# A change to a kernel

A Trainium2 kernel in raw Bass. Each change is traced through the code before it is run; then its result is given, and at the end why.

## The inputs

From the reference program:

~~~python
D_MODEL = 1024
BATCH = 1
SEQ = 256
DEPTH = 2
DEC_BATCH = 8
DEC_SEQ = 4
PAST_LEN = 2048
PAGE_SIZE = 128
N_MIXERS = 2
N_GLA_LAYERS = (DEPTH + 1) // 2
N_MLSTM_LAYERS = DEPTH // 2
N_DENSE_LAYERS = (DEPTH + 1) // 2
N_MOE_LAYERS = DEPTH // 2
QK_W = D_MODEL // 2
V_W = D_MODEL
GLA_HEADS = 4
GLA_DK = QK_W // GLA_HEADS
GLA_DV = V_W // GLA_HEADS
GLA_RANK = 16
GLA_TAU = 16.0
GLA_IN = 2 * QK_W + 2 * V_W + GLA_RANK
MLSTM_HEADS = 8
MLSTM_DK = QK_W // MLSTM_HEADS
MLSTM_DV = V_W // MLSTM_HEADS
GATE_CAP = 15.0
FORGET_BIAS = 3.0
MLSTM_IN = 2 * QK_W + 2 * V_W + 2 * MLSTM_HEADS
CHUNK = 64
D_FF = 2816
N_EXPERTS = 8
TOP_K = 2
D_FF_EXPERT = 3584
EPS = 1e-6
F32 = jnp.float32
kernel_name = 'gla_mlstm_hybrid_moe_decode_step'
~~~

The reference program's inputs, by name, type and shape:

~~~text
x_prompt: float32 [1, 256, 1024]
x_sample: float32 [8, 4, 1024]
state_gla_S: float32 [1, 8, 4, 128, 256]
state_mlstm_C: float32 [1, 8, 8, 64, 128]
state_mlstm_n: float32 [1, 8, 8, 64]
state_mlstm_m: float32 [1, 8, 8]
norm_mix: float32 [2, 1024]
norm_ffn: float32 [2, 1024]
norm_final: float32 [1024]
gla_w_in: float32 [1, 1024, 3088]
gla_w_a2: float32 [1, 16, 512]
gla_b_a: float32 [1, 512]
gla_g_norm: float32 [1, 4, 256]
gla_w_out: float32 [1, 1024, 1024]
mlstm_w_in: float32 [1, 1024, 3088]
mlstm_b_gate: float32 [1, 16]
mlstm_g_norm: float32 [1, 8, 128]
mlstm_w_out: float32 [1, 1024, 1024]
ffn_w_gu: float32 [1, 1024, 5632]
ffn_w_down: float32 [1, 2816, 1024]
moe_w_router: float32 [1, 1024, 8]
moe_b_router: float32 [1, 8]
moe_w_gu: float32 [1, 8, 1024, 7168]
moe_w_down: float32 [1, 8, 3584, 1024]
~~~

## The kernel

This version passes the check below. Parts that the changes do not touch are left out, as marked.

~~~python
from contextlib import ExitStack
import concourse.bass as bass
from concourse import mybir
F32 = mybir.dt.float32
F32R = mybir.dt.float32r
I32 = mybir.dt.int32
U32 = mybir.dt.uint32
ALU = mybir.AluOpType
ACT = mybir.ActivationFunctionType
AX_X = mybir.AxisListType.X
P = 128
D = 1024
# ... lines 13 to 15 left out
T = NP_ + NSM
L = 128
NC = NP_ // L
TT = 3
TS = [(0, P), (P, P), (NP_, NSM)]
# ... lines 21 to 30 left out
CAP = 96
# ... lines 32 to 34 left out
COLS = SLOT // KT
# ... lines 36 to 57 left out
def bank_plan():
    uses, turns = {}, [0] * 8
    def use(name, bank):
        uses[name] = (bank, turns[bank])
        turns[bank] += 1
    use("par", 7)
    for kt in range(KT):
        use(f"x{kt}", kt)
    for layer in range(2):
# ... lines 67 to 75 left out
        if layer == 0:
            pj("lr")
            pj("k0")
            for m in range(4):
                use(f"L0z{m}", 4 + m)
        else:
            pj("g")
            pj("k0")
# ... lines 84 to 127 left out
        for tt in range(2):
# ... lines 129 to 151 left out
        else:
            use("L1in0", 0)
            for p in range(NB):
                use(f"L1us{p}", (6, 7, 1, 2)[p % 4])
            use("L1r4", 0)
            use("L1r5", 3)
            use("L1ns", 5)
            use("L1r6", 6)
            for h in range(MH):
                if h == 4:
                    use("L1r7", 7)
                use(f"L1nb{h}", (0, 5, 1, 2)[h % 4])
            for m in range(8):
                use(f"L1w{m}", 3 + m % 5)
        if layer == 0:
            use("Fss", 3)
            for f in range(FFT):
                base = 0 if (f % 2 == 0) else 4
                use(f"Fg{f}", base)
                use(f"Fu{f}", base + 1)
            for m in range(8):
                use(f"Fw{m}", [2, 3, 6, 7][m % 4])
    use("Mlog", 2)
    for kt in range(KT):
        use(f"Mx{kt}", kt % 2)
    use("Mrank", 0)
    use("Mga0", 1)
    use("Mga1", 3)
    use("Mgt", 7)
    return uses, turns
GB, UB, YB, TB, MB = (0, 1), (2, 3), (4, 5), 6, 7
LAST = ((GB[0], 0), (GB[1], 0), (UB[0], 0), (UB[1], 0), (TB, 0), (MB, 1))
GAB = (GB[1], UB[1])
GATE_ROW = 32
LOW_ROW = 32
LOOP_TURNS = {0: 4, 1: 4, 2: 4, 3: 4, 4: 1, 5: 1, 6: STEPS, 7: 1}
ROWS = T + CAP
MANY = 4096
def trunk_kernel(nc, ins, outs):
    uses, static_turns = bank_plan()
    (y_p, y_s, S_p, C_p, n_p, m_p, S_s, C_s, n_s, m_s) = outs
    h_rows = nc.dram_tensor("h_rows", [ROWS, D], F32, kind="Internal").ap()
    x_rows = nc.dram_tensor("x_rows", [ROWS, D], F32, kind="Internal").ap()
    with ExitStack() as ctx:
        def sb(name, shape, dt=F32):
            return ctx.enter_context(nc.sbuf_tensor(name, shape, dt))
        def sem(name):
            return ctx.enter_context(nc.semaphore(name))
        with nc.sbuf_tensor("ring", [P, RING * SLOT], F32) as ring:
            pass
        ring_lo = sb("ring_lo", [P, RING * SLOT], F32R)
        xT = sb("xT", [P, KT, T])
        with nc.sbuf_tensor("hT_split", [P, KT * T], F32R) as hT_split:
            pass
        hT = sb("hT", [P, KT, T])
        rbc = sb("rbc", [P, 2, T])
        psum = [ctx.enter_context(nc.psum_tensor(f"bank{b}", [P, 512], F32)) for b in range(8)]
        ident = sb("ident", [P, P])
        ones = sb("ones", [P, P])
        before = sb("before", [P, P])
# ... lines 212 to 214 left out
        going = sb("going", [P, T])
# ... lines 216 to 287 left out
        k0 = area(1152, 4, T)
# ... lines 289 to 346 left out
        def es(name, shape, dt=F32):
            return expert_mem.enter_context(nc.sbuf_tensor(name, shape, dt))
        w_hi = es("w_hi", [P, SPLIT, SLOT], F32R)
        w_lo = es("w_lo", [P, SPLIT, SLOT], F32R)
        xg_hi = es("xg_hi", [P, KT, CAP], F32R)
        xg_lo = es("xg_lo", [P, KT, CAP], F32R)
# ... lines 353 to 357 left out
        h_tok = es("h_tok", [P, TT, D])
# ... lines 359 to 365 left out
        sel = es("sel", [P, TT, CAP])
# ... lines 367 to 393 left out
        hi_ready = sem("hi_ready")
# ... lines 395 to 398 left out
        v_chain = sem("v_chain")
# ... lines 400 to 429 left out
        weight_parts_ready = sem("weight_parts_ready")
        og_ready = sem("og_ready")
        thi_ready = sem("thi_ready")
        tlo_ready = sem("tlo_ready")
        gatehi_ready = sem("gatehi_ready")
        gatelo_ready = sem("gatelo_ready")
        gatelo_first = sem("gatelo_first")
        ohi_ready = sem("ohi_ready")
        olo_ready = sem("olo_ready")
        outhi_ready = sem("outhi_ready")
        outlo_ready = sem("outlo_ready")
        tanh_ready = sem("tanh_ready")
        fabs_ready = sem("fabs_ready")
        fln_ready = sem("fln_ready")
        mexpo_ready = sem("mexpo_ready")
        mexp_ready = sem("mexp_ready")
        q_half = sem("q_half")
        dmp_ready = sem("dmp_ready")
        dexp_ready = sem("dexp_ready")
        qw_ready = sem("qw_ready")
        norm_ready = sem("norm_ready")
        n_new_ready = sem("n_new_ready")
        prompt_S_stored = sem("prompt_S_stored")
        prompt_C_stored = sem("prompt_C_stored")
# ... lines 454 to 459 stand in the diff
        hg_ready = sem("hg_ready")
        h_scaled = sem("h_scaled")
        rsq_ready = sem("rsq_ready")
        rmean_ready = sem("rmean_ready")
        rinv_ready = sem("rinv_ready")
        r_ready = sem("r_ready")
        gates_ready = sem("gates_ready")
        items_ready = sem("items_ready")
        pick_ready = sem("pick_ready")
        logit_ready = sem("logit_ready")
        prob_ready = sem("prob_ready")
        chosen_ready = sem("chosen_ready")
        table_ready = sem("table_ready")
        sel_ready = sem("sel_ready")
        ye_hi_ready = sem("ye_hi_ready")
        tok_ready = sem("tok_ready")
        row_taken = sem("row_taken")
        marked = sem("marked")
        g_chain = sem("g_chain")
        rows_zero = sem("rows_zero")
        rows_stored = sem("rows_stored")
        scattered = sem("scattered")
        gathered = sem("gathered")
        last_ready = sem("last_ready")
# ... lines 484 to 507 left out
        def full(name):
            b, k = uses[name]
            return bank_full[b], k + 1
        def copied(name):
            b, k = uses[name]
# ... lines 513 to 515 left out
        def loop_before(b, k, i):
            return bank_free[b], i * LOOP_TURNS[b] + (static_turns[b] + k)
# ... lines 518 to 542 left out
        QUARTER = SLOT // 4
# ... lines 544 to 588 left out
        def turned_hi(ac, nth, i):
            ac.wait_ge(*loop_full(TB, nth, i))
            ac.activation(aT_hi[nth % 2], psum[TB][:, 0:4 * CAP].rearrange("p (f c) -> p f c", f=4), ACT.Copy).then_inc(hi_ready, 1)
        block = ctx.enter_context(nc.Block())
        @block.sync
        def _(sp):
# ... lines 595 to 660 left out
            for n in range(2 * (TT - 1)):
                tt, half = divmod(n + 2, 2)
                t0, m = TS[tt]
                cols = slice(half * 512, (half + 1) * 512)
                dst = y_p[0, t0:t0 + m, cols] if tt < 2 else y_s.rearrange("b t d -> (b t) d")[:, cols]
                sp.wait_ge(out_ready, n + 1)
                sp.dma_start(dst, x_acc[0:m, tt, cols]).then_inc(out_stored, 16)
        @block.gpsimd
        def _(gp):
# ... lines 670 to 679 left out
            c(gp.memset(ones[:, :], 1.0))
# ... lines 681 to 695 left out
            c(gp.memset(going[:, :], 1.0))
            c(gp.memset(going[:, 0:NP_:L], 0.0))
            c(gp.memset(going[:, NP_:T:NS], 0.0))
# ... lines 699 to 721 left out
            def normed_low(l):
                gp.wait_ge(*full(("L0lr", "L1g")[l]))
                for kt in range(KT):
                    gp.wait_ge(thi_ready, KT * l + kt + 1)
                    gp.tensor_tensor(th_lo[kt], hT[:, kt, :], th_hi[kt].bitcast(F32), ALU.subtract).then_inc(tlo_ready, 1)
                raw, hi, lo = gate_parts(l, 0)
                gp.wait_ge(gatehi_ready, 4 * l + 1)
                gp.tensor_tensor(lo, raw, hi.bitcast(F32), ALU.subtract).then_inc(gatelo_first, 1)
# ... lines 730 to 825 left out
            gp.memset(h_tok[:, 2, :], 0.0).then_inc(tok_cleared, 1)
# ... lines 827 to 839 left out
            gp.wait_ge(h_scaled, TT)
            token_rows(h_rows, h_tok, rows_stored)
# ... lines 842 to 853 left out
            gp.tensor_tensor(cand_v[:, 1:1 + TT, :, :], pos3[:, :, 0:NE].unsqueeze(2).broadcast_to([P, TT, 2, NE]),
                             cand_skip[:, :, :].unsqueeze(1).broadcast_to([P, TT, 2, NE]), ALU.subtract)
# ... lines 856 to 864 left out
            last_sum(pos3[:, :, NE:NE + MORE], slice(1, 1 + TT))
            last_sum(gate3[:, :, NE:NE + MORE], slice(1 + TT, n_values))
# ... lines 867 to 871 left out
            with gp.Fori(0, n_items) as i:
                gp.wait_ge(*loop_before(MB, 0, i))
# ... lines 874 to 879 left out
                gp.wait_ge(*loop_before(MB, 1, i))
# ... lines 881 to 889 left out
        def _(pe):
            taken = [0]
            def begin(name):
                b, k = uses[name]
                if k:
                    pe.wait_ge(bank_free[b], k)
                return psum[b]
            def end(mm, name):
                mm.then_inc(bank_full[uses[name][0]], 1)
            pe.wait_ge(const_ready, N_FIRST)
            bk = begin("x0")
            for n in range(11):
                pe.matmul(bk[:, 0:P], ones[:, :], ident[:, :], start=True, stop=True)
# ... lines 903 to 912 left out
            def norm_of_sum(i, name):
                bk = begin(name)
                pe.wait_ge(sq_added, (KT - 1) * i)
                end(pe.matmul(bk[:, 0:T], ones[:, :], hT[:, 0, :], start=True, stop=True), name)
                normed[0] = i // 2
            def norm(i, name):
                bk = begin(name)
                for kt in range(KT):
                    pe.wait_ge(sq_ready, KT * i + kt + 1)
                    mm = pe.matmul(bk[:, 0:T], ones[:, :], hT[:, kt, :], start=(kt == 0), stop=(kt == KT - 1))
# ... lines 923 to 931 left out
            def three(out, w_hi_, w_lo_, x_hi, x_lo, first, last):
                pe.matmul(out, w_hi_, x_hi, start=first, stop=False, skip_group_check=True)
                pe.matmul(out, w_hi_, x_lo, start=False, stop=False, skip_group_check=True)
                return pe.matmul(out, w_lo_, x_hi, start=False, stop=last, skip_group_check=True)
# ... lines 936 to 943 left out
            def first_tile():
# ... lines 945 to 948 left out
                for kt in range(KT):
                    pe.wait_ge(qhi_first, kt // 2 + 1)
                    pe.wait_ge(hlo_ready, kt + 1)
                    pe.matmul(bk[:, 0:T], hi[:, kt, 0:P], mh_hi[:, kt, :], start=(kt == 0), stop=False, skip_group_check=True)
                    pe.matmul(bk[:, 0:T], hi[:, kt, 0:P], mh_lo[:, kt, :], start=False, stop=False, skip_group_check=True)
                sums = begin("L0ss")
                for q in range(4):
                    pe.wait_ge(qlo_first, q + 1)
                    for kt in (2 * q, 2 * q + 1):
                        mm = pe.matmul(bk[:, 0:T], lo[:, kt, 0:P], mh_hi[:, kt, :], start=False, stop=(kt == KT - 1), skip_group_check=True)
                    for kt in (2 * q, 2 * q + 1):
                        pe.wait_ge(sq_ready, kt + 1)
                        sq = pe.matmul(sums[:, 0:T], ones[:, :], hT[:, kt, :], start=(kt == 0), stop=(kt == KT - 1))
# ... lines 962 to 965 left out
            def qk_tile(l, which, m):
# ... lines 967 to 971 left out
                o = slice(m % 2 * P, (m % 2 + 1) * P)
# ... lines 973 to 1000 left out
            def r_tile(l, m):
# ... lines 1002 to 1014 left out
                o = slice(m % 2 * P, (m % 2 + 1) * P)
# ... lines 1016 to 1022 left out
            def out_product(bk, hi, lo, l, a, kt):
                o = slice(a * P, (a + 1) * P)
                return three(bk[:, 0:T], hi[:, kt, o], lo[:, kt, o], o_hi[l][:, kt, :], o_lo[l][:, kt, :], kt == 0, kt == KT - 1)
            def out_proj(l):
                hi, lo = out_weights(l, 0)
                banks = [psum[uses[f"L{l}w{m}"][0]] for m in range(2)]
# ... lines 1029 to 1047 left out
            def token_tile(kt):
# ... lines 1049 to 1056 left out
                bk = psum[uses["Mlog"][0]]
                for tt, (t0, n) in enumerate(TS):
                    mm = pe.matmul(bk[0:n, tt * NE:(tt + 1) * NE], xT[:, kt, t0:t0 + n], w_rt[:, kt, :],
                                   start=(kt == 0 and tt == 0), stop=(kt == KT - 1), skip_group_check=True)
# ... lines 1061 to 1092 left out
            for tt, (t0, n) in enumerate(TS):
# ... lines 1094 to 1096 left out
                for h in range(GH):
                    mm = pe.matmul(bk[0:n, h * n:(h + 1) * n], k0[:, h, t0:t0 + n], q0[:, h, t0:t0 + n], start=True, stop=True)
# ... lines 1099 to 1121 left out
            def update_sample1(p):
                pe.wait_ge(kb_ready, NB + p + 1)
                bk = begin(f"L1us{p}")
                for g in range(MH):
                    mm = pe.matmul(bk[:, g // 2 * MDV:(g // 2 + 1) * MDV], kb1[:, p % 2, g * P:(g + 1) * P],
                                   v3_all[:, g * MDV:(g + 1) * MDV], start=(g == 0), stop=(g == MH - 1), skip_group_check=True)
                end(mm, f"L1us{p}")
            def own_part(tt, n, scores, names, done=False):
                per = 8 // len(names)
                for half, name in enumerate(names):
                    bk = begin(name)
                    for m in range(per):
                        g = per * half + m
                        mm = pe.matmul(bk[:, m * n:(m + 1) * n], v_tok[0:n, tt, g * P:(g + 1) * P], scores(g),
                                       start=(m == 0), stop=done, skip_group_check=True)
# ... lines 1137 to 1139 left out
            def state_part(l, c, state, query):
                pe.wait_ge(*copied(f"{l}up{c - 1}a"))
                pe.wait_ge(*copied(f"{l}up{c - 1}b"))
                for half, x in enumerate("ab"):
                    name = f"{l}o{c}{x}"
                    bk = psum[uses[name][0]]
                    for m in range(4):
                        g = 4 * half + m
                        mm = pe.matmul(bk[:, m * L:(m + 1) * L], state(g), query(g), start=False, stop=True, skip_group_check=True)
# ... lines 1149 to 1168 left out
            for b in range(NB):
                pe.wait_ge(S_loaded[b], 16)
                for h in range(GH):
                    mm = pe.matmul(inter[h * NSM:(h + 1) * NSM, 0:GDV], qm0[:, b, h, :], Ss[b][:, h, :],
                                   start=(b == 0), stop=(b == NB - 1), skip_group_check=True)
# ... lines 1174 to 1179 left out
            by_half_head = psum[uses["L0o2"][0]][:, 0:8 * NSM].rearrange("p (h a t) -> p a h t", h=GH, a=2)
            for a in range(2):
                mm = pe.matmul(by_half_head[:, a], o_tok0[:, a * P:(a + 1) * P], ident[:, :],
                               start=False, stop=True, skip_group_check=True)
# ... lines 1184 to 1207 left out
            for c in range(FBLK):
                for x in "gu":
                    hi, lo = split_weights(1, KT)
                    for m in range(2):
                        name = f"F{x}{2 * c + m}"
                        bk = begin(name)
                        for kt in range(KT):
                            if c == 0 and x == "g" and m == 0:
                                pe.wait_ge(hlo_ready, KT + kt + 1)
                            o = slice(m * P, (m + 1) * P)
# ... lines 1218 to 1223 left out
            for c in range(D // COLS):
                banks = [begin(f"Fw{2 * c + m}") for m in range(2)]
                for g, (f0, k) in enumerate(DG):
                    hi, lo = split_weights(1, k)
                    for m in range(2):
                        o = slice(m * P, (m + 1) * P)
# ... lines 1230 to 1293 left out
            def norm_steps(js):
                bk = psum[uses["L1nu"][0]]
                w = NC + NB
                for j in js:
                    for c in range(NC):
                        pe.matmul(bk[:, j * w + c:j * w + c + 1], kz[:, c, j * P:(j + 1) * P], ones[:, 0:1], start=True, stop=True)
# ... lines 1300 to 1330 left out
            den = psum[uses["L1den"][0]]
            def den_own(tt, t0, n, Pm):
                for g in range(MH):
                    pe.matmul(den[0:MH, t0:t0 + n], head_col[0:n, g, :], Pm[:, g, :], start=(tt == 0 and g == 0),
                              stop=False, skip_group_check=True)
            def inter1():
                pe.wait_ge(norm_ready, 1)
                for g in range(MH):
                    pe.matmul(den[0:MH, L:2 * L], n_cols[:, 1, g, :], qwz[:, g, L:2 * L],
                              start=False, stop=True, skip_group_check=True)
# ... lines 1341 to 1358 left out
            def own_samples():
# ... lines 1360 to 1363 left out
                for g in range(MH):
                    mm = pe.matmul(den[0:MH, NP_:T], head_col[:, g, :], qn[:, g, :], start=False, stop=True, skip_group_check=True)
# ... lines 1366 to 1374 left out
            for b in range(NB):
                pe.wait_ge(S_loaded[b], 16 + 32)
                for j in range(4):
                    r = j % 2 * 2 * NSM
                    mm = pe.matmul(inter[r:r + 2 * NSM, j // 2 * MDV:(j // 2 + 1) * MDV], qm1[:, b, 2 * j:2 * j + 2, :], Cs[b][:, j, :],
                                   start=(b == 0 and j < 2), stop=(b == NB - 1), skip_group_check=True)
# ... lines 1381 to 1386 left out
            for a in range(2):
                mm = pe.matmul(psum[uses["L1o2"][0]][:, a * P:(a + 1) * P], o_tok1[:, a * P:(a + 1) * P],
                               ident[:, :], start=False, stop=True, skip_group_check=True)
# ... lines 1390 to 1394 left out
            bk = begin("L1ns")
            for g in range(MH):
                pe.wait_ge(osq_ready, GH + g + 1)
                mm = pe.matmul(bk[0:MH, 0:T], head_col[:, g, :], sq1[:, g, :], start=(g == 0), stop=(g == 7))
            end(mm, "L1ns")
            update_sample1(7)
            r_tile("L1", 6)
            pe.wait_ge(f_ready, 2)
            for h in range(MH):
                norm_row("L1", h)
                if h == 3:
                    r_tile("L1", 7)
            out_proj(1)
            for m in out_tiles(1):
                for kt in token_after[m]:
                    token_tile(kt)
            bk = begin("Mga1")
            for n in range(11):
                pe.matmul(bk[:, 0:T], ones[:, :], going[:, :], start=True, stop=True)
            pe.wait_ge(chosen_ready, 1)
            bk = begin("Mrank")
            pe.matmul(bk[:, 0:TT * NE], before[:, :], chosen[:, :, :], start=True, stop=False, skip_group_check=True)
            for s in range(TT):
                n = TT - s
                mm = pe.matmul(bk[:, (s + 1) * NE:(TT + 1) * NE].rearrange("p (a e) -> p a e", a=n), ones[:, :],
# ... lines 1420 to 1437 stand in the diff
                for tt in range(TT):
                    mm = pe.matmul(out[0:CAP, 0:2], sel[:, tt, :], gate_token[:, tt, :], start=(tt == 0), stop=(tt == TT - 1))
                return mm
            pe.wait_ge(gates_ready, 1)
            end(item_rows(begin("Mgt")), "Mgt")
            pe.wait_ge(items_ready, 1)
            n_items = pe.value_load(tab_i[0:1, 15:16], min_val=NE, max_val=NE + MORE)
            gather(1)
            def scatter(n, i):
                half, tt = divmod(n, TT)
                b, k = LAST[n]
                pe.wait_ge(ye_lo_ready, half + 1)
                pe.wait_ge(*loop_before(b, k, i))
                cols = slice(half * 512, (half + 1) * 512)
                pe.matmul(psum[b][:, :], selT[:, tt * P:(tt + 1) * P], ye_hi[:, cols], start=True, stop=False, skip_group_check=True)
                pe.matmul(psum[b][:, :], selT[:, tt * P:(tt + 1) * P], ye_lo[:, cols], start=False, stop=True,
                          skip_group_check=True).then_inc(bank_full[b], 1)
            def output_read(i):
                for b in YB:
                    pe.wait_ge(bank_free[b], i + (static_turns[b] + 1))
            pe.wait_ge(pad_zero, 2)
            with pe.Fori(0, n_items) as i:
                def parts(kind, nth, x):
                    at = expert_at[kind, nth, x]
                    pe.wait_ge(wlo_ready, i * PER + (at + 1))
                    k = 2 if kind == "d" else HALF
                    return [w.rearrange("p (k n) -> p k n", k=k) for w in (w_hi[:, at % SPLIT, :], w_lo[:, (at + 1) % SPLIT, :])]
                def project(kind, nth):
                    b = (GB if kind == "g" else UB)[nth % 2]
                    pe.wait_ge(*loop_before(b, nth // 2, i))
                    for x in range(2):
                        if kind == "g" and nth == 0:
                            pe.wait_ge(*loop_before(GAB[x], 0, i))
                        hi, lo = parts(kind, nth, x)
                        for m in range(HALF):
                            kt = x * HALF + m
                            mm = three(psum[b][0:CAP, :], xg_hi[:, kt, :], xg_lo[:, kt, :], hi[:, m, :], lo[:, m, :],
                                       kt == 0, kt == KT - 1)
                        mm.then_inc(*((split_used, 1) if x == 0 else (bank_full[b], 1)))
                def turn_act(nth):
                    pe.wait_ge(*loop_before(UB[nth % 2], nth // 2 + 1, i))
                    pe.wait_ge(*loop_before(TB, nth, i))
                    for f in range(4):
                        mm = pe.transpose(psum[TB][:, f * CAP:(f + 1) * CAP], act[:, f * P:(f + 1) * P], ident[0:CAP, 0:CAP])
                    mm.then_inc(bank_full[TB], 1)
                def down(nth, xs=(0, 1)):
                    pe.wait_ge(*loop_before(TB, nth + 1, i))
                    if nth == 0:
                        output_read(i)
                    for x in xs:
                        hi, lo = parts("d", nth, x)
                        for half in range(2):
                            c = slice(half * 512, (half + 1) * 512)
                            for m in range(2):
                                f = 2 * x + m
                                end_ = nth == STEPS - 1 and f == 3
                                mm = three(psum[YB[half]][0:CAP, :], aT_hi[nth % 2][:, f, :], aT_lo[nth % 2][:, f, :], hi[:, m, c], lo[:, m, c],
                                           nth == 0 and f == 0, end_)
                            if end_:
                                mm.then_inc(bank_full[YB[half]], 1)
                        if not end_:
                            mm.then_inc(split_used, 1)
                def next_tokens(i):
                    pe.wait_ge(gathered, i * 16 + 16)
                    for half in range(2):
                        b = GAB[half]
                        pe.wait_ge(*loop_before(b, 3, i))
                        for m in range(4):
                            kt = 4 * half + m
                            mm = pe.transpose(psum[b][:, m * CAP:(m + 1) * CAP], xg_tok[:, kt * P:(kt + 1) * P], ident[0:CAP, 0:CAP])
# ... lines 1508 to 1510 left out
                for nth in range(1, STEPS):
                    project("g", nth)
                    turn_act(nth - 1)
                    if nth == 3:
                        pe.wait_ge(sel_ready, i + 1)
                        pe.wait_ge(*loop_before(MB, 0, i))
                        item_rows(psum[MB]).then_inc(bank_full[MB], 1)
# ... lines 1518 to 1526 left out
            pe.wait_ge(*loop_before(MB, 0, n_items))
            for tt in range(TT):
                mm = pe.transpose(psum[MB][0:CAP, tt * P:(tt + 1) * P], sel[:, tt, :], ident[:, :])
            mm.then_inc(bank_full[MB], 1)
            pe.wait_ge(*loop_before(MB, 1, n_items))
# ... lines 1532 to 1534 left out
        def _(ac):
            chain = [0]
            def step(ins_):
                chain[0] += 1
                ins_.then_inc(a_chain, 1)
                ac.wait_ge(a_chain, chain[0])
            def take(name):
                b, k = uses[name]
                ac.wait_ge(bank_full[b], k + 1)
                return psum[b]
            def free(ins_, name):
                ins_.then_inc(bank_free[uses[name][0]], 1)
# ... lines 1547 to 1620 left out
            def values(l, after):
                for s in range(D // COLS):
                    cols = slice(s * COLS, (s + 1) * COLS)
                    for tt in range(2):
                        name = f"{l}v{s}{tt}"
                        free(ac.activation(v_tok[:, tt, cols], take(name)[:, 0:COLS], ACT.Copy), name)
                    bk = take(f"{l}v{s}2")
                    ac.activation(v_tok[0:NSM, 2, cols], bk[0:NSM, 0:COLS], ACT.Copy)
                    ac.activation(v3[:, cols], bk[0:STACK, 0:COLS], ACT.Copy).then_inc(v3hi_ready, 1)
# ... lines 1630 to 1645 left out
            def gate(l, m, func):
                free(ac.activation(gate_r[:, m, :], take(f"{l}r{m}")[:, 0:T], func, bias=zero), f"{l}r{m}")
            def output(l, o, tt):
                if tt < 2:
                    for half, x in enumerate("ab"):
                        name = f"{l}o{tt}{x}"
                        free(ac.activation(o[:, 4 * half:4 * half + 4, tt * P:(tt + 1) * P],
                                           take(name)[:, :].rearrange("p (g t) -> p g t", g=4), ACT.Copy), name)
                else:
                    name = l + "o2"
                    free(ac.activation(o[:, :, NP_:T], take(name)[:, 0:8 * NSM].rearrange("p (g t) -> p g t", g=8), ACT.Copy), name)
            def first_quarter(q):
                raw, hi, _ = split_parts(0, 0)
                cols = slice(q * QUARTER, (q + 1) * QUARTER)
                ac.wait_ge(slot_loaded[0], 16)
                ac.activation(hi[:, cols], raw[:, cols], ACT.Copy).then_inc(qhi_first, 1)
# ... lines 1662 to 1668 left out
            for kt in range(KT):
# ... lines 1670 to 1673 left out
                ac.activation(hT[:, kt, :], xT[:, kt, :] if kt in (0, 3) else psum[kt][:, 0:T], ACT.Square, bias=zero).then_inc(sq_ready, 1)
# ... lines 1675 to 1681 left out
            free(ac.activation(lr_sb[:, :], take("L0lr")[0:RANK, 0:T], ACT.Copy), "L0lr")
# ... lines 1683 to 1717 left out
            free(ac.activation(o_tok0[:, :], take("L0in0")[:, 0:GDV], ACT.Copy), "L0in0")
# ... lines 1719 to 1795 left out
            free(ac.activation(o_tok1[:, :], take("L1in0")[:, 0:2 * MDV], ACT.Copy), "L1in0")
# ... lines 1797 to 1825 left out
            for kt in range(KT):
# ... lines 1827 to 1829 left out
                cols = slice(kt * P, (kt + 1) * P)
                ac.activation(x_acc[:, 0:2, cols], bk[:, 0:2 * P].rearrange("p (a b) -> p a b", a=2), ACT.Copy)
                free(ac.activation(x_acc[0:NSM, 2, cols], bk[0:NSM, 2 * P:3 * P], ACT.Copy), f"Mx{kt}")
# ... lines 1833 to 1835 left out
                if kt in (KT - 3, KT - 1):
                    part, cols = (0, slice(0, (kt + 1) * P)) if kt < KT - 1 else (1, slice((KT - 2) * P, D))
                    ac.wait_ge(*copied(f"Mx{kt}"))
                    ac.wait_ge(*copied(f"Mx{kt - 1}"))
                    for tt, (t0, n) in enumerate(TS):
                        ac.activation(squares[0:n, tt, cols], x_acc[0:n, tt, cols], ACT.Square, bias=zero[0:n],
# ... lines 1842 to 1846 left out
            for tt, (t0, n) in enumerate(TS):
                ac.activation(h_tok[0:n, tt, :], h_tok[0:n, tt, :], ACT.Copy, scale=r_tok[0:n, tt:tt + 1]).then_inc(h_scaled, 1)
# ... lines 1849 to 1853 left out
            def read_output(i, out):
                ac.wait_ge(scattered, i * 16 + 16)
                for half in range(2):
                    b = YB[half]
                    ac.wait_ge(bank_full[b], i + static_turns[b])
                    ac.wait_ge(*loop_before(b, 0, i))
                    yield b, ac.activation(out[:, half * 512:(half + 1) * 512], psum[b][0:CAP, :], ACT.Copy, scale=slot_gate[:, 0:1])
            def next_hi(i):
                for half in range(2):
                    ac.wait_ge(*loop_full(GAB[half], 3, i))
                    ac.activation(xg_hi[:, 4 * half:4 * half + 4, :],
                                  psum[GAB[half]][:, 0:4 * CAP].rearrange("p (k c) -> p k c", k=4), ACT.Copy).then_inc(hi_ready, 1)
            ac.wait_ge(pad_zero, 2)
            with ac.Fori(0, n_items) as i:
                for j in range(1, PER):
# ... lines 1869 to 1876 left out
                    if due and due[0] == "g" and due[2] == 1:
# ... lines 1878 to 1880 left out
                        ac.wait_ge(*loop_before(UB[t % 2], t // 2, i))
                        ac.activation(sg[:, t % 2, :], psum[b][0:CAP, :], ACT.Silu, bias=zero[0:CAP]).then_inc(bank_free[b], 1)
# ... lines 1883 to 1888 left out
            for i, (b, k) in enumerate(LAST):
                half, tt = divmod(i, TT)
                n, cols = TS[tt][1], slice(half * 512, (half + 1) * 512)
                ac.wait_ge(*loop_before(b, k + 1, n_items))
                ac.activation(h_tok[0:n, tt, cols], x_acc[0:n, tt, cols], ACT.Square, bias=zero[0:n], scale=D ** -0.5,
# ... lines 1894 to 1907 left out
        def _(ve):
            chain = [0]
            def step(ins_):
                chain[0] += 1
                ins_.then_inc(v_chain, 1)
                ve.wait_ge(v_chain, chain[0])
            def take(name):
                b, k = uses[name]
                ve.wait_ge(bank_full[b], k + 1)
                return psum[b]
            def free(ins_, name):
                ins_.then_inc(bank_free[uses[name][0]], 1)
            def free_step(ins_, name):
                free(ins_, name)
# ... lines 1922 to 1928 left out
            def row_lo(parts, x, done):
                ve.tensor_tensor(parts[LOW_ROW:LOW_ROW + MH, :], x, parts[0:MH, :].bitcast(F32), ALU.subtract).then_inc(done, 1)
# ... lines 1931 to 1933 left out
            def input_lo(i, hi, lo, kt):
                ve.wait_ge(hhi_ready, KT * i + kt + 1)
                stt(lo[:, kt, :], xT[:, kt, :], gain(i, kt), hi[:, kt, :].bitcast(F32), ALU.mult, ALU.subtract).then_inc(hlo_ready, 1)
            def norm(i, name):
                free(ve.tensor_scalar(rbc[:, 0, :], take(name)[:, 0:T], 1.0 / D, EPS, ALU.mult, ALU.add), name)
# ... lines 1939 to 1947 left out
            def mixer_lo(g, n):
                raw, hi, lo = split_parts(g, n)
                ve.wait_ge(fhi_ready, PART_BEFORE[g] + n + 1)
                ve.tensor_tensor(lo, raw, hi.bitcast(F32), ALU.subtract).then_inc(mlo_ready, 1)
            def residual(prefix, tiles_):
                for m in tiles_:
                    name = f"{prefix}{m}"
                    free(ve.tensor_tensor(xT[:, m, :], xT[:, m, :], take(name)[:, 0:T], ALU.add), name)
# ... lines 1956 to 1961 left out
            def value_tile(l, m):
# ... lines 1963 to 1966 left out
                free(ve.tensor_tensor(out[:, NP_:NP_ + STACK].rearrange("p (r t) -> p r t", r=3),
                                      bk[:, NP_:T].unsqueeze(1).broadcast_to(three_times),
                                      rbc[:, 1, NP_:T].unsqueeze(1).broadcast_to(three_times), ALU.mult), name)
            def values_lo(l, n_before, s):
# ... lines 1971 to 1973 left out
                free(ve.tensor_tensor(v, psum[uses[name][0]][NSM:2 * NSM, 0:COLS], v.bitcast(F32), ALU.subtract), name)
            def gate_lo(l, n):
                raw, hi, lo = gate_parts(l, n)
                ve.wait_ge(gatehi_ready, 4 * l + n + 1)
                ve.tensor_tensor(lo, raw, hi.bitcast(F32), ALU.subtract).then_inc(gatelo_ready, 1)
            def out_lo(l, n):
                raw, hi, lo = out_parts(l, n)
                ve.wait_ge(outhi_ready, D // COLS * l + n + 1)
                ve.tensor_tensor(lo, raw, hi.bitcast(F32), ALU.subtract).then_inc(outlo_ready, 1)
            def gated_lo(l, o, g):
                ve.wait_ge(ohi_ready, KT * l + g + 1)
                ve.tensor_tensor(o_lo[l][:, g, :], o[:, g, :], o_hi[l][:, g, :].bitcast(F32), ALU.subtract).then_inc(olo_ready, 1)
            def gated(l, o, heads, tiles_, g0):
                lows = {1: (0, 1, 2, 3), 3: (4, 5, 6, 7)} if heads == GH else {3: (0, 1, 2, 3), 5: (4,), 6: (5,), 7: (6, 7)}
                for h in range(heads):
# ... lines 1989 to 1993 left out
                    free(ins_, f"{l}nb{h}")
# ... lines 1995 to 1999 left out
            for kt in range(KT):
                bk = take(f"x{kt}")
                ve.wait_ge(hhi_ready, kt + 1)
                stt(mh_lo[:, kt, :], bk[:, 0:T], gain(0, kt), mh_hi[:, kt, :].bitcast(F32), ALU.mult, ALU.subtract).then_inc(hlo_ready, 1)
                if kt in (0, 3):
                    free(ve.tensor_copy(xT[:, kt, :], bk[:, 0:T]), f"x{kt}")
            raw, hi, lo = split_parts(0, 0)
            for q in range(4):
                cols = slice(q * QUARTER, (q + 1) * QUARTER)
                ve.wait_ge(qhi_first, q + 1)
                ve.tensor_tensor(lo[:, cols], raw[:, cols], hi[:, cols].bitcast(F32), ALU.subtract).then_inc(qlo_first, 1)
            def turned_rows(kts):
                for kt in kts:
                    ve.wait_ge(sq_ready, kt + 1)
                    free(ve.tensor_copy(xT[:, kt, :], psum[kt][:, 0:T]), f"x{kt}")
            turned_rows((1, 2))
            def read_query(m):
                free(ve.tensor_tensor(q0[:, m, :], take(f"L0q{m}")[:, 0:T], rbc[:, 1, :], ALU.mult), f"L0q{m}")
# ... lines 2018 to 2033 left out
            def read_key(m):
                free(stt(k0[:, m, :], take(f"L0k{m}")[:, 0:T], float(P) ** -0.5, rbc[:, 1, :], ALU.mult, ALU.mult), f"L0k{m}")
            read_key(0)
            mixer_lo(0, N_QK)
            for h in range(4):
                ve.wait_ge(ln_ready, h + 1)
                step(stt(t1[:, h, :], t1[:, h, :], 0.0, t2[:, h, :], ALU.min, ALU.subtract))
                ve.tensor_tensor_scan(cum[:, h, :], going[:, :], t1[:, h, :], 0.0, ALU.mult, ALU.add).then_inc(cum_ready, 1)
# ... lines 2042 to 2051 left out
            for (out, _), (x, last) in zip(chunks(t2), chunks(cum)):
                ve.tensor_tensor(out, last, x, ALU.subtract).then_inc(cum_ready, 1)
            x = cum[:, :, 0:NP_].rearrange("p h (c t) -> p h c t", c=NC)
            ve.wait_ge(cum_ready, 7)
            ve.tensor_tensor(x, x, mid[:, :, :].unsqueeze(3).broadcast_to([P, 4, NC, L]), ALU.subtract).then_inc(cum_ready, 1)
# ... lines 2057 to 2067 left out
            ve.tensor_tensor(kend[:, :, :], k0[:, :, :], t2[:, :, :], ALU.mult).then_inc(kend_ready, 1)
# ... lines 2069 to 2073 left out
            ve.tensor_tensor(k0[:, :, :], k0[:, :, :], t1[:, :, :], ALU.mult).then_inc(qg_ready, 1)
# ... lines 2075 to 2085 left out
            for tt in range(2):
                free(ve.tensor_copy(kz[:, tt, :], take(f"L0kt{tt}")[:, :]), f"L0kt{tt}")
            ve.wait_ge(k3hi_ready, 1)
            k_lo = k3_0[2 * NSM:STACK, :]
            free(ve.tensor_tensor(k_lo, take("L0kt2")[2 * NSM:STACK, :], k_lo.bitcast(F32), ALU.subtract), "L0kt2")
            for tt in range(TT):
                n = TS[tt][1]
                bk = take(f"L0sc{tt}")[0:n, 0:GH * n].rearrange("p (h t) -> p h t", h=GH)
                if tt == 2:
                    free(ve.tensor_tensor(P0s, bk, over_heads(causal_s[:, :], GH), ALU.mult), "L0sc2")
                    continue
                first, second = slice(0, L // 2), slice(L // 2, L)
                ve.tensor_tensor(P0[first, tt, :, first], bk[first, :, first], over_heads(causal[first, first], GH), ALU.mult)
                free(ve.tensor_tensor(P0[:, tt, :, second], bk[:, :, second], over_heads(causal[:, second], GH), ALU.mult), f"L0sc{tt}")
# ... lines 2100 to 2118 left out
            def keep_state(p):
                b = S_TURN[p]
                ve.wait_ge(S_loaded[b], 16)
                for half, x in enumerate("ab"):
# ... lines 2123 to 2128 left out
                    free(ins_, name)
# ... lines 2130 to 2140 left out
            ve.tensor_copy(m_chunk[:, 2, 0:1], rows[:, 2, 0:1]).then_inc(bank_free[uses["L0ns"][0]], 1)
# ... lines 2142 to 2144 left out
            def last_bits(n):
                raw, hi, lo = split_parts(1, n)
                ve.wait_ge(fhi_ready, PART_BEFORE[1] + n + 1)
                ve.tensor_tensor(lo, raw, hi.bitcast(F32), ALU.subtract).then_inc(flo_ready, 1)
# ... lines 2149 to 2163 left out
            for f0 in range(0, FFT, 2):
                for f in (f0, f0 + 1):
                    free(ve.tensor_tensor(ffg[:, f % 2, :], take(f"Fg{f}")[:, 0:T], rbc[:, 1, :], ALU.mult), f"Fg{f}")
                for f in (f0, f0 + 1):
# ... lines 2168 to 2171 left out
                    ve.tensor_tensor(ffa_lo[f], ffp[f % 2], ffa_hi[:, f, :].bitcast(F32), ALU.subtract).then_inc(ffa_ready, 1)
# ... lines 2173 to 2187 left out
            def read_query1(m):
# ... lines 2189 to 2191 left out
                free(ve.tensor_tensor(qz[64:128, 2 * m + 1, :], bk[64:128, 0:T], rbc[64:128, 1, :], ALU.mult), f"L1q{m}")
            def read_key1(m):
                free(stt(k1[:, m, :], take(f"L1k{m}")[:, 0:T], 64.0 ** -0.5, rbc[:, 1, :], ALU.mult, ALU.mult), f"L1k{m}")
# ... lines 2195 to 2204 left out
            free(ve.tensor_scalar(rows[:, 1, :], bk[GATE_ROW:GATE_ROW + MH, 0:T], b_f[GATE_ROW:GATE_ROW + MH, 0:1], None, ALU.add), "L1g")
# ... lines 2206 to 2211 left out
            step(stt(rows[:, 1, :], rows[:, 1, :], 0.0, rows[:, 2, :], ALU.min, ALU.subtract))
            step(ve.tensor_tensor_scan(rows[:, 3, :], going[0:MH, :], rows[:, 1, :], 0.0, ALU.mult, ALU.add))
            ve.tensor_scalar(rows[:, 9, :], going[0:MH, :], 1.0, 3e38, ALU.subtract, ALU.mult)
            step(ve.tensor_tensor(rows[:, 2, :], rows[:, 0, :], rows[:, 3, :], ALU.subtract))
# ... lines 2216 to 2223 left out
            def both(out, x, y, op):
                for t0, t1_, c0, n in ((0, NP_, 0, NC), (NP_, T, NC, NB)):
                    w = (t1_ - t0) // n
                    ins_ = ve.tensor_tensor(rows[:, out, t0:t1_].rearrange("p (c t) -> p c t", c=n),
# ... lines 2228 to 2236 left out
            ve.tensor_tensor(rows[:, 6, :], rows[:, 4, :], rows[:, 3, :], ALU.subtract)
# ... lines 2238 to 2267 left out
            for j in range(4):
                ve.wait_ge(*copied(f"L1q{j}"))
                bk = take(f"L1wb{j}")
                for a in range(2):
                    r = slice(64 * a, 64 * a + 64)
# ... lines 2273 to 2295 left out
            def decay_scores(tt):
# ... lines 2297 to 2300 left out
                for hf in range(halves):
                    name = f"L1sc{tt}{hf}" if tt < 2 else "L1sc2"
                    o = out[:, per * hf:per * (hf + 1), :]
                    free(ve.tensor_tensor(o, o, take(name)[0:n, 0:per * n].rearrange("p (h t) -> p h t", h=per), ALU.mult), name)
# ... lines 2305 to 2321 left out
            ve.tensor_tensor(k_lo, kz[2 * NSM:STACK, NC, :], k_lo.bitcast(F32), ALU.subtract).then_inc(k3_ready, 1)
# ... lines 2323 to 2341 left out
            def add_memory(C, bk, half):
                v = bk[:, :].rearrange("p (j a v) -> p j a v", j=2, a=2)
                for a in range(2):
                    r = slice(64 * a, 64 * a + 64)
                    o = C[r, 2 * half:2 * half + 2, :]
                    ins_ = ve.tensor_tensor(o, o, v[r, :, a, :], ALU.add)
# ... lines 2348 to 2368 left out
            free(ve.tensor_copy(n_turned[:, :], take("L1nt")[0:4 * (NB + 1), 0:P]), "L1nt")
            out_lo(1, 0)
            gate_lo(1, 3)
            def keep_memory(b):
# ... lines 2373 to 2376 left out
                free(ins_, f"L1us{b}")
# ... lines 2378 to 2393 left out
            ve.tensor_copy(m_chunk[:, 2, 0:1], rows[:, 0, 0:1]).then_inc(bank_free[uses["L1ns"][0]], 1)
# ... lines 2395 to 2402 left out
            def token_gain(kt):
                ve.wait_ge(*copied(f"Mx{kt}"))
                cols = slice(kt * P, (kt + 1) * P)
                ve.tensor_tensor(h_tok[:, 0:2, cols], x_acc[:, 0:2, cols], g_ffn[:, cols].unsqueeze(1).broadcast_to([P, 2, P]), ALU.mult)
                ve.tensor_tensor(h_tok[0:NSM, 2, cols], x_acc[0:NSM, 2, cols], g_ffn[0:NSM, cols], ALU.mult).then_inc(hg_ready, 1)
            def weight_lo(j, i):
                src, s = expert_slot(j)
                ve.wait_ge(whi_ready, i * PER + (j + 1))
                ve.tensor_tensor(w_lo[:, (j + 1) % SPLIT, :], src, w_hi[:, j % SPLIT, :].bitcast(F32), ALU.subtract)\
# ... lines 2412 to 2441 left out
            ve.tensor_tensor(st[:, 5, :], top_p[:, :, 1], top_p[:, :, 0], ALU.subtract).then_inc(logit_ready, 1)
# ... lines 2443 to 2455 left out
            def select(at):
                for tt in range(TT):
                    yield ve.tensor_scalar(sel[:, tt, :], slot_no[:, :], tab_pos[:, at(tt)], None, ALU.is_equal)
            for ins_ in select(lambda tt: slice(tt, tt + 1)):
                ins_.then_inc(sel_first, 1)
            step(ve.tensor_tensor(flag[:, :, :], count[:, :].unsqueeze(1).broadcast_to([P, 2, NE]), cand_skip[:, :, :], ALU.is_gt))
            f16 = flag[:, :, :].rearrange("p k e -> p (k e)")
            o16 = order[:, :, :].rearrange("p k e -> p (k e)")
            step(ve.tensor_tensor_scan(o16, ones[:, 0:2 * NE], f16, 0.0, ALU.mult, ALU.add))
            step(ve.tensor_scalar(tab_f[:, 15:16], o16[:, 2 * NE - 1:2 * NE], float(NE), None, ALU.add))
            ve.tensor_copy(tab_i[:, 15:16], tab_f[:, 15:16]).then_inc(items_ready, 1)
            ve.wait_ge(prob_ready, 1)
            step(ve.tensor_scalar(st[:, 1, :], st[:, 0, :], 1.0, None, ALU.add))
            step(ve.reciprocal(st[:, 1, :], st[:, 1, :]))
            step(ve.tensor_tensor(st[:, 0, :], st[:, 0, :], st[:, 1, :], ALU.mult))
            ve.tensor_tensor(oh1[:, :, :], oh1[:, :, :], spread(st[:, 1, :]), ALU.mult)
            step(ve.tensor_tensor(oh2[:, :, :], oh2[:, :, :], spread(st[:, 0, :]), ALU.mult))
            step(ve.tensor_tensor(gates[:, :, :], oh1[:, :, :], oh2[:, :, :], ALU.add))
            gate3 = tab_gate[:, :].rearrange("p (i t) -> p t i", t=TT)
            ve.tensor_copy(gate3[:, :, 0:NE], gates[:, :, :])
            ve.wait_ge(tok_ready, 2)
            ve.tensor_copy(gate_token[:, :, 0:1], gates[:, :, 0:1]).then_inc(gates_ready, 1)
            step(ve.tensor_tensor(o16, o16, f16, ALU.mult))
            ve.tensor_tensor(pick[:, :, :], o16.unsqueeze(1).broadcast_to([P, MORE, 2 * NE]),
                             more_no[:, :].unsqueeze(2).broadcast_to([P, MORE, 2 * NE]), ALU.is_equal).then_inc(pick_ready, 1)
            def tokens_lo(half, bk):
# ... lines 2482 to 2500 stand in the diff
                m = TS[tt][1]
                ve.wait_ge(*loop_full(b, k, i))
                o = x_acc[0:m, tt, half * 512:(half + 1) * 512]
                ve.tensor_tensor(o, o, psum[b][0:m, :], ALU.add).then_inc(bank_free[b], 1)
            def output_lo(half):
                b = YB[half]
                cols = slice(half * 512, (half + 1) * 512)
                ve.wait_ge(ye_hi_ready, half + 1)
                stt(ye_lo[:, cols], psum[b][0:CAP, :], slot_gate[:, 0:1], ye_hi[:, cols].bitcast(F32), ALU.mult, ALU.subtract)\
                    .then_inc(ye_lo_ready, 1)
            def turned_lo(nth, i):
                ve.wait_ge(hi_ready, i * HI_TURNS + (2 + nth + 1 + (2 if nth == STEPS - 1 else 0)))
                ve.tensor_tensor(aT_lo[nth % 2], psum[TB][:, 0:4 * CAP].rearrange("p (f c) -> p f c", f=4),
                                 aT_hi[nth % 2].bitcast(F32), ALU.subtract).then_inc(bank_free[TB], 1)
            with ve.Fori(0, n_items) as i:
                for j in range(1, PER):
                    due = expert_order[j - SPLIT] if j >= SPLIT else None
                    if due and due[0] == "u" and due[2] == 1:
                        t = due[1]
                        b = UB[t % 2]
                        ve.wait_ge(*loop_before(GB[t % 2], t // 2 + 1, i))
                        ve.wait_ge(*loop_full(b, t // 2, i))
                        ve.tensor_tensor(act[:, :], sg[:, t % 2, :], psum[b][0:CAP, :], ALU.mult).then_inc(bank_free[b], 1)
                    weight_lo(j, i)
                    if due and due[0] == "g" and due[2] == 1 and due[1]:
# ... lines 2526 to 2531 left out
                    if due == ("g", 4, 0):
# ... lines 2533 to 2537 left out
                        next_rows(psum[MB]).then_inc(bank_free[MB], 1)
                    if due == ("u", STEPS - 1, 1):
                        turned_lo(STEPS - 1, i)
                        for half in range(2):
                            ve.wait_ge(hi_ready, i * HI_TURNS + (2 + STEPS - 1 + half + 1))
                            tokens_lo(half, psum[GAB[half]]).then_inc(bank_free[GAB[half]], 1)
                weight_lo(0, i + 1)
            for tt in range(TT):
                ins_ = ve.tensor_scalar(sel[:, tt, :], slot_no[:, :], tab_pos[:, bass.ds(n_items * TT + (tt - TT), 1)], None, ALU.is_equal)
# ... lines 2547 to 2549 left out
            ve.tensor_copy(selT[:, :], psum[MB][0:CAP, 0:TT * P]).then_inc(bank_free[MB], 1)
# ... lines 2551 to 2562 left out
            for tt in range(1, TT):
                for half in range(2):
                    n, cols = TS[tt][1], slice(half * 512, (half + 1) * 512)
                    stt(x_acc[0:n, tt, cols], x_acc[0:n, tt, cols], st[0:n, 5, tt:tt + 1], g_final[0:n, cols], ALU.mult, ALU.mult)\
# ... lines 2567 to 2589 left out
~~~

## The check

Each version is built for the chip and then run in the instruction-level simulator with its race detector on. The run must end, and the outputs must be finite and agree with the reference within bounds. A version can fail by a data race, a semaphore race, a deadlock, NaN or inf, wrong values, a read of memory that it has not written, or a refusal by the build. The simulator fills memory that was never written with NaN and refuses most reads of bytes that still belong to an earlier tile. The race detector takes semaphore waits and drains, with what follows from them, as order. Queue order serves between TensorE's matmuls and transposes, except in the row-tile case below; on another engine it does not order a compute instruction's write after an earlier compute instruction's read, whatever the distance. It also counts as data races, when nothing orders them, two engines on one PSUM bank and 32-partition quadrant, reads included; two matmuls from different row tiles of one tiling mode into one bank and quadrant; and two Pool instructions in which different Q7 cores both read or both write the same 16 partitions, the cores being counted from each operand's start partition. A wait on an engine's compute instruction covers its earlier compute instructions. Most reads of SBUF or PSUM bytes last written under another tensor's name are refused, padding included.

## Change 1, to the kernel above

~~~diff
--- before.py
+++ after.py
@@ -454,6 +454,7 @@
         small_stored = sem("small_stored")
         pad_zero = sem("pad_zero")
         sel_first = sem("sel_first")
+        pair_gathered = sem("pair_gathered")
         tok_cleared = sem("tok_cleared")
         w_rt_scaled = sem("w_rt_scaled")
         g_loaded = sem("g_loaded")
@@ -1420,18 +1421,21 @@
                                chosen[:, s, :].unsqueeze(1).broadcast_to([P, n, NE]), start=False, stop=(s == TT - 1),
                                skip_group_check=True)
             end(mm, "Mrank")
-            for n in range(2):
-                pe.matmul(psum[uses["Mga1"][0]][:, 0:T], ones[:, :], going[:, :], start=True, stop=True)
+            pe.matmul(psum[uses["Mga1"][0]][:, 0:T], ones[:, :], going[:, :], start=True, stop=True)
             def gather(half):
                 bk = begin(f"Mga{half}")
-                for tt in range(TT):
-                    if half == 0:
-                        pe.wait_ge(h_scaled, tt + 1)
-                        pe.wait_ge(sel_first, tt + 1)
-                    for m in range(4):
-                        kt = 4 * half + m
-                        mm = pe.matmul(bk[:, m * CAP:(m + 1) * CAP], h_tok[:, tt, kt * P:(kt + 1) * P], sel[:, tt, :],
-                                       start=(tt == 0 and m == 0), stop=(tt == TT - 1), skip_group_check=True)
+                pairs = ((0, 1, 2, 3),) if half == 0 else ((0, 1), (2, 3))
+                for pair in pairs:
+                    for tt in range(TT):
+                        if half == 0:
+                            pe.wait_ge(h_scaled, tt + 1)
+                            pe.wait_ge(sel_first, tt + 1)
+                        for m in pair:
+                            kt = 4 * half + m
+                            mm = pe.matmul(bk[:, m * CAP:(m + 1) * CAP], h_tok[:, tt, kt * P:(kt + 1) * P], sel[:, tt, :],
+                                           start=(tt == 0 and m == 0), stop=(tt == TT - 1), skip_group_check=True)
+                    if pair[-1] == 1:
+                        mm.then_inc(pair_gathered, 1)
                 end(mm, f"Mga{half}")
             gather(0)
             def item_rows(out):
@@ -2482,19 +2486,28 @@
                 o = slice(4 * half, 4 * half + 4)
                 return ve.tensor_tensor(xg_lo[:, o, :], bk[:, 0:4 * CAP].rearrange("p (k c) -> p k c", k=4),
                                         xg_hi[:, o, :].bitcast(F32), ALU.subtract)
-            def first_tokens(half):
-                bk = take(f"Mga{half}")
-                ve.tensor_copy(xg_hi[:, 4 * half:4 * half + 4, :], bk[:, 0:4 * CAP].rearrange("p (k c) -> p k c", k=4)).then_inc(hi_ready, 1)
-                ve.wait_ge(hi_ready, half + 1)
-                free(tokens_lo(half, bk), f"Mga{half}")
+            def first_tokens(half, n, turn):
+                bk = psum[uses[f"Mga{half}"][0]]
+                o, cols = slice(n, n + 4 // turn), slice((n - 4 * half) * CAP, (n - 4 * half + 4 // turn) * CAP)
+                x = bk[:, cols].rearrange("p (k c) -> p k c", k=4 // turn)
+                if n == 4:
+                    step(ve.tensor_copy(xg_hi[:, o, :], x))
+                else:
+                    ve.tensor_copy(xg_hi[:, o, :], x).then_inc(hi_ready, 1)
+                    ve.wait_ge(hi_ready, half + 1)
+                return ve.tensor_tensor(xg_lo[:, o, :], x, xg_hi[:, o, :].bitcast(F32), ALU.subtract)
             def next_rows(bk):
                 ve.tensor_copy(gate_next[:, :], bk[0:CAP, 0:1])
                 return ve.tensor_scalar(row_next[:, :], bk[0:CAP, 1:2], float(MANY), pad_row[:, 0:1], ALU.add, ALU.min)
-            first_tokens(0)
+            take("Mga0")
+            free(first_tokens(0, 0, 1), "Mga0")
             free(next_rows(take("Mgt")), "Mgt")
             ve.wait_ge(items_ready, 1)
             n_items = ve.value_load(tab_i[0:1, 15:16], min_val=NE, max_val=NE + MORE)
-            first_tokens(1)
+            ve.wait_ge(pair_gathered, 1)
+            first_tokens(1, 4, 2)
+            take("Mga1")
+            free(first_tokens(1, 6, 2), "Mga1")
             def add_piece(n, i):
                 half, tt = divmod(n, TT)
                 b, k = LAST[n]
~~~

### Trace

1. Hunks in diff order.
- Hunk 1 adds the semaphore `pair_gathered`.
- Hunk 2 (TensorE) cuts the two filler matmuls into the `Mga1` bank to one. It splits `gather(1)` into pairs (0, 1) and (2, 3), each looping over `tt` 0..2. It adds `mm.then_inc(pair_gathered, 1)` when `pair[-1] == 1`. Touched: banks 1 and 3 (`use("Mga0", 1)`, `use("Mga1", 3)`), `h_tok`, `sel`, `bank_full`.
- Hunk 3 (VectorE) rewrites `first_tokens` to take `(half, n, turn)`. Half 0 is still read in one piece. Half 1 is read in two pieces, the first after `pair_gathered` ≥ 1 and the second after `take("Mga1")`. Touched: `xg_hi`, `xg_lo`, `hi_ready`, `v_chain`, `bank_free`.

2. The filler matmul. It writes `psum[3][:, 0:T]` with `start=True`, and the earlier `bk = begin("Mga1")` already stands before the eleven fillers into the same bank. Removing one takes no wait or increment with it. The later `begin("Mga1")` in `gather(1)` repeats the same wait. TensorE writes land in issue order, so the fillers finish before the gather. Only warmth is affected.

3. `gather(0)` by hand. `pairs = ((0, 1, 2, 3),)`, so `pair[-1]` is 3 and `pair_gathered` is not incremented. For `tt` = 0, 1, 2 the waits are `h_scaled` ≥ 1, 2, 3 and `sel_first` ≥ 1, 2, 3, followed by m = 0..3. The final `mm` (tt = 2, m = 3) carries `bank_full[1]`. This is the same sequence as before.

4. `gather(1)` by hand.
- Pair (0, 1), tt = 0: m = 0 goes to columns 0:96 with `start=True`, and m = 1 to 96:192 with `start=False`.
- tt = 1 and tt = 2 add to the same columns. The tt = 2, m = 1 matmul carries `pair_gathered` += 1.
- Pair (2, 3), tt = 0: columns 192:288 and 288:384, `start=False`. Then tt = 1 and tt = 2, and the last matmul carries `bank_full[3]` += 1.

Do columns 192:384 accumulate onto the fillers' values? The Trainium skill's PSUM page states that a `first_mm` matmul clears the bits of the whole 2 KiB bank on the quadrants it writes. The m = 0, tt = 0 matmul writes 128 partitions, so all four quadrants are cleared. The m = 2 and m = 3 columns are not written between that clear and pair (2, 3), so their tt = 0 matmuls overwrite and tt = 1, 2 add. The values come out right.

5. `stop` flags. `stop=(tt == TT - 1)` is true at m = 1 of the first pair, before the second pair begins. The same PSUM page says `last_mm` has no observable effect, and `skip_group_check=True` stays on these calls. The sums are not harmed.

6. `first_tokens` indices.
- `(0, 0, 1)`: `o` = 0:4, columns 0:384, k = 4.
- `(1, 4, 2)`: `o` = 4:6, columns (4-4)*96 = 0 to (0+2)*96 = 192, k = 2.
- `(1, 6, 2)`: `o` = 6:8, columns 192:384, k = 2.

All lie inside `xg_hi [P, KT, CAP]` with KT = 8, and inside the 512-column bank. Each subtract has one PSUM operand (`x`) and one SBUF operand, so the limit of one PSUM tensor input is kept.

7. `hi_ready` counts. Half 0 brings it to 1 and waits for `half + 1` = 1. The n = 4 piece uses `step`, which increments `v_chain` and waits on it, so the copy into `xg_hi[:, 4:6]` is ordered before the subtract that reads it. The n = 6 piece brings `hi_ready` to 2 and waits for 2. The total of 2 before the loop is unchanged, matching the `2 + nth + 1` offset in `turned_lo`. Both pieces are written before TensorE reads them: `project("g", 0)` at x = 1 waits `loop_before(GAB[1], 0, 0)` on bank 3, whose `bank_free` increment is on the n = 6 subtract. A wait on that instruction covers the earlier n = 4 ones.

8. Deadlock check. VectorE waits `pair_gathered` ≥ 1 after its own `items_ready` increment and after freeing `Mga0` and `Mgt`. TensorE reaches `gather(1)` after `items_ready` ≥ 1 and `begin("Mga1")`, which needs only earlier frees of bank 3. Nothing TensorE needs before the pair increment comes after VectorE's wait. One increment meets one wait, so no semaphore race appears on `pair_gathered`.

9. What orders VectorE's first read of bank 3 against TensorE's second pair? VectorE runs `ve.wait_ge(pair_gathered, 1)` and then `step(ve.tensor_copy(xg_hi[:, o, :], x))`, with `x` in `psum[3][:, 0:192]` on all 128 partitions. TensorE, having issued the matmul that increments `pair_gathered`, goes straight on to six more matmuls into `bk[:, 192:384]` of the same bank 3, all 128 partitions. In `gather` no `pe.wait_ge` stands between the pairs for half 1: the two waits are under `if half == 0`. So TensorE does not wait for the read.

10. Does VectorE wait for the second pair before that read? `take("Mga1")`, the wait on `bank_full[3]`, comes after `first_tokens(1, 4, 2)`. The copy and the subtract of the n = 4 piece both precede it. The only edge is from pair (0, 1) to the read; pair (2, 3) lies after that edge on TensorE and is concurrent with the read.

11. Do disjoint columns save it? The columns are 0:192 against 192:384, so the bytes differ and the data would be right in a byte-exact model. The PSUM page, however, puts the collision at bank × 32-partition quadrant, and measures it even at disjoint columns of one bank. The check counts two engines on one bank and quadrant as a data race, reads included. Both accesses cover all four quadrants of bank 3.

12. Could timing separate them? The increment fires at completion of the tt = 2, m = 1 matmul, while the six following matmuls are already queued behind it. VectorE may well be waiting by then, so overlap is likely in fact; in order terms nothing separates the two sides.

13. The remaining accesses. `take("Mga0")` before `first_tokens(0, 0, 1)` keeps bank 1 ordered after the whole of half 0. The n = 6 read follows `bank_full[3]`, so it is ordered after every gather matmul. The total semaphore count stands partly in left-out lines; one more is added, and no limit is shown to be reached.

14. Weighing. Values, counts and shapes hold. The single fault is the unordered pair on bank 3: VectorE's copy and subtract of columns 0:192 against TensorE's matmuls into 192:384. It is present on every schedule, since no wait closes it. The forecast is a data race of the PSUM bank kind, reported at the n = 4 piece.

Verdict before the run: it fails with a data race (chance of passing: 4 in 100).

### Result

The version failed with a data race.

~~~text
PsumBankConflict: PSUM bank conflict (core 0): DVE READ(bank3) and the earlier PE WRITE(bank3) both use PSUM bank 3, partitions 0-31, and nothing orders them: the earlier instruction is PE instruction #3740 and engine DVE is only synchronized with PE instructions through #3734.
Prior Instruction I-5818 :  PE Matmult out=[dt.float32@bank3_set+288:[[512, 128], [1, 96]]] in=[dt.float32@sel_set+192:[[288, 128], [1, 96]], dt.float32@h_tok_set+2944:[[3072, 128], [1, 128]]] start_tensor_calc=False stop_tensor_calc=True tile_size=(128, 128) tile_position=(0, 0)  update:S[bank_full3]++1
Current Instruction I-8967 : DVE TensorCopy wait:S[pair_gathered]>=1 out=[dt.float32r@xg_hi_set+384:[[768, 128], [1, 192]]] in=[dt.float32@bank3_set:[[512, 128], [1, 192]]]  update:S[v_chain]++1
~~~

## Trying a fix

Steps 9 to 11 found this fault: DVE's TensorCopy of bank3, 192 elements after `pair_gathered` >= 1, meets PE instruction #3740 (write at bank3+288, m = 3, carrying `bank_full3`), while DVE is synchronized only through #3734. The pairs need separate banks; a wait between them would remove the intended overlap.

~~~diff
--- before.py
+++ after.py
@@ -178,4 +178,5 @@
     use("Mga0", 1)
     use("Mga1", 3)
+    use("Mgp", 6)
     use("Mgt", 7)
     return uses, turns
@@ -455,5 +456,4 @@
         pad_zero = sem("pad_zero")
         sel_first = sem("sel_first")
-        pair_gathered = sem("pair_gathered")
         tok_cleared = sem("tok_cleared")
         w_rt_scaled = sem("w_rt_scaled")
@@ -1424,7 +1424,8 @@
             pe.matmul(psum[uses["Mga1"][0]][:, 0:T], ones[:, :], going[:, :], start=True, stop=True)
             def gather(half):
-                bk = begin(f"Mga{half}")
                 pairs = ((0, 1, 2, 3),) if half == 0 else ((0, 1), (2, 3))
                 for pair in pairs:
+                    name = "Mgp" if pair[-1] == 1 else f"Mga{half}"
+                    bk = begin(name)
                     for tt in range(TT):
                         if half == 0:
@@ -1434,8 +1435,6 @@
                             kt = 4 * half + m
                             mm = pe.matmul(bk[:, m * CAP:(m + 1) * CAP], h_tok[:, tt, kt * P:(kt + 1) * P], sel[:, tt, :],
-                                           start=(tt == 0 and m == 0), stop=(tt == TT - 1), skip_group_check=True)
-                    if pair[-1] == 1:
-                        mm.then_inc(pair_gathered, 1)
-                end(mm, f"Mga{half}")
+                                           start=(tt == 0 and m == pair[0]), stop=(tt == TT - 1), skip_group_check=True)
+                    end(mm, name)
             gather(0)
             def item_rows(out):
@@ -2488,5 +2487,5 @@
                                         xg_hi[:, o, :].bitcast(F32), ALU.subtract)
             def first_tokens(half, n, turn):
-                bk = psum[uses[f"Mga{half}"][0]]
+                bk = psum[uses["Mgp" if n == 4 else f"Mga{half}"][0]]
                 o, cols = slice(n, n + 4 // turn), slice((n - 4 * half) * CAP, (n - 4 * half + 4 // turn) * CAP)
                 x = bk[:, cols].rearrange("p (k c) -> p k c", k=4 // turn)
@@ -2505,6 +2504,6 @@
             ve.wait_ge(items_ready, 1)
             n_items = ve.value_load(tab_i[0:1, 15:16], min_val=NE, max_val=NE + MORE)
-            ve.wait_ge(pair_gathered, 1)
-            first_tokens(1, 4, 2)
+            take("Mgp")
+            free(first_tokens(1, 4, 2), "Mgp")
             take("Mga1")
             free(first_tokens(1, 6, 2), "Mga1")
~~~

Pair (0, 1) now fills bank 6 and pair (2, 3) bank 3, each opening with its own `start=True`, so the early read shares no bank with the running matmuls. `Mgp` adds one full and one free to bank 6, which `static_turns` carries into the loop. The bank 3 free still covers both pieces of `xg_hi` and `xg_lo`. The risk is a left-out line that counts or touches bank 6 otherwise; it looks small. Chance of passing: 88 in 100.

The patched version passed the check.

The pass confirms that separate banks cure the fault: the early read of bank 6 meets no matmul still writing there, and the overlap with pair (2, 3) in bank 3 is kept. It costs one more turn of bank 6, and `take("Mgp")` replaces `pair_gathered`. The run does not separate the hunks, so none is proven alone, and the patched version was not run on a chip.

## Why change 1 failed

The deciding rule, in the check's text and the Trainium skill's PSUM page, goes by bank and 32-partition quadrant. Before the change, `take("Mga1")` stood ahead of every read of the gathered values in bank 3, and its count came from the last gather matmul.

A chip would be exposed: the PSUM page reports that TensorE writes and VectorE reads overlapping in time on one bank and quadrant, disjoint columns included, raised `PSUM_COLLISION` in every measured execute. Whether they overlap here was not run.

The trace in hindsight. Steps 9 to 11 decided it and hold. Step 9's "six more matmuls" recounts as 3 values of `tt` times 2. Step 12's "overlap is likely in fact" was a guess on timing, which the result leaves open, since the checker reports missing order. Step 13 leaned on unprinted lines for the semaphore total; the failing version ran in the simulator, so the build accepted it, and the patched version drops the added semaphore.

To carry over. When a PSUM result is split so another engine can read part of it early, check that the producer's remaining writes go to another bank or other quadrants, or wait for the read; different columns of one bank are not enough.
